# A change to a kernel

A Trainium2 kernel in Tile for eight cores. Each change is traced through the code before it is run; then its result is given, and at the end why.

## The inputs

From the reference program:

~~~python
D_MODEL = 1024
BATCH = 1
SEQ = 1024
DEPTH = 2
N_MIXERS = 2
EXPAND = 2
D_INNER = EXPAND * D_MODEL
CONF_KERNEL = 31
HEADDIM = 64
SSD_HEADS = D_INNER // HEADDIM
SSD_GROUPS = 4
D_STATE = 128
SSD_CONV = 5
CHUNK = 128
SSD_CONV_DIM = D_INNER + 2 * SSD_GROUPS * D_STATE
SSD_IN = D_INNER + SSD_CONV_DIM + 2 * SSD_HEADS
N_CONF_LAYERS = (DEPTH + 1) // 2
N_SSD_LAYERS = DEPTH // 2
EPS = 1e-5
kernel_name = "bidir_conformer_ssd_hybrid"
_drawn_inputs = setup_float32
def setup_float32(seed: int = 0) -> dict:
    key = jax.random.key(0)
    ks = jax.random.split(key, 20)
    f32 = jnp.float32
    NC, NS = N_CONF_LAYERS, N_SSD_LAYERS
    x = jax.random.normal(ks[0], (BATCH, SEQ, D_MODEL), f32)
    norm_w = 1.0 + 0.02 * jax.random.normal(ks[1], (DEPTH, D_MODEL), f32)
    final_norm_w = 1.0 + 0.02 * jax.random.normal(ks[2], (D_MODEL,), f32)
    cm_w_in = jax.random.normal(ks[3], (NC, D_MODEL, 3 * D_INNER), f32) * D_MODEL ** -0.5
    cm_dw_w = jax.random.normal(ks[4], (NC, CONF_KERNEL, D_INNER), f32) * CONF_KERNEL ** -0.5
    cm_dw_b = 0.02 * jax.random.normal(ks[5], (NC, D_INNER), f32)
    cm_ln_w = 1.0 + 0.02 * jax.random.normal(ks[6], (NC, D_INNER), f32)
    cm_ln_b = 0.02 * jax.random.normal(ks[7], (NC, D_INNER), f32)
    cm_w_out = jax.random.normal(ks[8], (NC, D_INNER, D_MODEL), f32) * D_INNER ** -0.5
    ssd_w_in = jax.random.normal(ks[9], (NS, D_MODEL, SSD_IN), f32) * D_MODEL ** -0.5
    ssd_conv_w = jax.random.normal(ks[10], (NS, SSD_CONV, SSD_CONV_DIM), f32) * SSD_CONV ** -0.5
    ssd_conv_b = 0.02 * jax.random.normal(ks[11], (NS, SSD_CONV_DIM), f32)
    u = jax.random.uniform(ks[12], (NS, 2, SSD_HEADS), f32)
    dt0 = jnp.exp(u * (math.log(0.1) - math.log(0.001)) + math.log(0.001))
    ssd_dt_bias = dt0 + jnp.log(-jnp.expm1(-dt0))
    ssd_A_log = jnp.log(jax.random.uniform(ks[13], (NS, 2, SSD_HEADS), f32, 1.0, 16.0))
    ssd_D = 1.0 + 0.1 * jax.random.normal(ks[14], (NS, SSD_HEADS), f32)
    ssd_norm_w = 1.0 + 0.02 * jax.random.normal(ks[15], (NS, D_INNER), f32)
    ssd_w_out = jax.random.normal(ks[16], (NS, D_INNER, D_MODEL), f32) * D_INNER ** -0.5
    return {"x": x, "norm_w": norm_w, "final_norm_w": final_norm_w,
            "cm_w_in": cm_w_in, "cm_dw_w": cm_dw_w, "cm_dw_b": cm_dw_b,
            "cm_ln_w": cm_ln_w, "cm_ln_b": cm_ln_b, "cm_w_out": cm_w_out,
            "ssd_w_in": ssd_w_in, "ssd_conv_w": ssd_conv_w, "ssd_conv_b": ssd_conv_b,
            "ssd_dt_bias": ssd_dt_bias, "ssd_A_log": ssd_A_log, "ssd_D": ssd_D,
            "ssd_norm_w": ssd_norm_w, "ssd_w_out": ssd_w_out}
def setup_float32(seed=0):
    import zlib
    import numpy as np
    out = dict(_drawn_inputs(seed))
    spreads = {}
    factors = {'final_norm_w': 2.783,
     'cm_dw_b': 3.303,
     'cm_ln_w': 5.369,
     'cm_ln_b': 6.457,
     'ssd_conv_b': 2.683,
     'ssd_norm_w': 3.952}
    for name, (base, spread) in spreads.items():
        noise = np.random.default_rng([zlib.crc32(name.encode()), seed]).standard_normal(out[name].shape)
        drawn = base * np.exp(spread * noise) if base else spread * noise
        out[name] = __import__('jax').numpy.asarray(drawn.astype(out[name].dtype))
    for name, factor in factors.items():
        out[name] = (out[name] * factor).astype(out[name].dtype)
    return out
def setup_inputs():
    return {k: jnp.asarray(v).astype(jnp.bfloat16) for k, v in setup_float32(0).items()}
~~~

## The kernel

This version passes the check below. Parts that the changes do not touch are left out, as marked.

~~~python
from contextlib import ExitStack
import concourse.bass as bass
from concourse import mybir
BF = mybir.dt.bfloat16
F32 = mybir.dt.float32
ACT = mybir.ActivationFunctionType
ALU = mybir.AluOpType
ENG = mybir.EngineType
G = [list(range(8))]
EPS = 1e-5
def input_shard_spec():
    return {}
def kernel(tc, ins, outs):
    nc = tc.nc
    x = ins["x"][0]
    out = outs[0][0]
    sdma = nc.sync.dma_start
    gdma = nc.gpsimd.dma_start
    with (
        tc.sbuf_pool(name="const", bufs=1) as cp,
        tc.sbuf_pool(name="big", bufs=1) as bp,
        tc.sbuf_pool(name="work", bufs=2) as wp,
        tc.psum_pool(name="psum", bufs=1) as pp,
        tc.tile_pool(name="dram", bufs=1, space=bass.MemoryType.DRAM) as dp,
        ExitStack() as order,
    ):
        def k4(name, shape):
            return bp.tile(shape, BF, name=name, tag="k4", bufs=7)
        def k2(name, shape):
            return bp.tile(shape, BF, name=name, tag="k2", bufs=10)
        def k8(name, shape):
            return bp.tile(shape, BF, name=name, tag="k8", bufs=4)
        def ps_mm(name="mm"):
            return pp.tile([128, 512], F32, name=name, tag="mm", bufs=4)
        def ps_acc(name="acc"):
            return pp.tile([128, 512], F32, name=name, tag="acc", bufs=2)
        def ps_tp(name="tp"):
            return pp.tile([128, 1024], BF, name=name, tag="tp", bufs=2)
        man = {ENG.SP, ENG.PE, ENG.Activation, ENG.Pool}
        order.enter_context(tc.manual_schedule(engines=man | {ENG.DVE}))
        xt = [k4(f"xt{i}", [128, 2, 1024]) for i in range(4)]
        for i in range(2):
            sdma(out=xt[i][:], in_=x[i * 256:(i + 1) * 256, :].rearrange("(a p) d -> p a d", p=128))
        pid = nc.sync.partition_id()
        grp = pid // 2
        odd = pid % 2
        win = ins["cm_w_in"][0].rearrange("(k p) n -> p k n", p=128)
        wv = [k4(f"w1_{j}", [128, 8, 256]) for j in range(3)]
        for j in range(2):
            sdma(out=wv[j][:], in_=win[:, :, bass.ds(pid * 256 + 2048 * j, 256)])
        for i in range(2, 4):
            sdma(out=xt[i][:], in_=x[i * 256:(i + 1) * 256, :].rearrange("(a p) d -> p a d", p=128))
        sdma(out=wv[2][:], in_=win[:, :, bass.ds(pid * 256 + 4096, 256)])
        dww = cp.tile([32, 256], BF, name="dww")
        nc.vector.memset(dww[:], 0.0)
        sdma(out=dww[0:31, :], in_=ins["cm_dw_w"][0][:, bass.ds(pid * 256, 256)])
        vec = cp.tile([38, 128], BF, name="vec")
        cbias = ins["ssd_conv_b"][0]
        cw = ins["ssd_conv_w"][0]
        rows = lambda v: v.rearrange("(k p) -> k p", p=128)
        sdma(out=vec[0:16, :], in_=rows(ins["cm_ln_w"][0]))
        sdma(out=vec[16:18, :], in_=rows(ins["ssd_norm_w"][0][bass.ds(pid * 256, 256)]))
        sdma(out=vec[18:20, :], in_=rows(ins["cm_dw_b"][0][bass.ds(pid * 256, 256)]))
        sdma(out=vec[20:21, :], in_=rows(cbias[bass.ds(grp * 128 + odd * 512 + 2048, 128)]))
        for b in range(2):
            sdma(out=vec[21 + 5 * b:26 + 5 * b, :], in_=cw[:, bass.ds(pid * 256 + 128 * b, 128)])
        sdma(out=vec[31:36, :], in_=cw[:, bass.ds(grp * 128 + odd * 512 + 2048, 128)])
        sdma(out=vec[36:38, :], in_=rows(cbias[bass.ds(pid * 256, 256)]))
        rowb = cp.tile([128, 5, 4], BF, name="rowb")
        sdma(out=rowb[:, 0:2, :], in_=ins["ssd_dt_bias"][0][:, bass.ds(pid * 4, 4)].partition_broadcast(128))
        sdma(out=rowb[:, 2:4, :], in_=ins["ssd_A_log"][0][:, bass.ds(pid * 4, 4)].partition_broadcast(128))
        sdma(out=rowb[:, 4, :], in_=ins["ssd_D"][0, bass.ds(pid * 4, 4)].partition_broadcast(128))
        warm = cp.tile([128, 512], BF, name="warm")
        nc.vector.memset(warm[:], 0.5)
        def keep_warm(n):
            ps = pp.tile([128, 512], F32, name="wps", tag="tp", bufs=2)
            for _ in range(n):
                nc.tensor.matmul(ps[:], lhsT=warm[:, 0:128], rhs=warm[:], start=True, stop=True)
        keep_warm(15)
        onesf = cp.tile([128, 128], F32, name="onesf")
        nc.gpsimd.memset(onesf[:], 1.0)
        identf = cp.tile([128, 128], F32, name="identf")
        nc.gpsimd.affine_select(out=identf[:], in_=onesf[:], compare_op=ALU.is_equal, fill=0.0, base=0,
                                pattern=[[-1, 128]], channel_multiplier=1)
        ident = cp.tile([128, 128], BF, name="ident")
        nc.vector.tensor_copy(out=ident[:], in_=identf[:])
        mhalf = cp.tile([128, 8], F32, name="mhalf")
        nc.gpsimd.memset(mhalf[:], -0.5)
        vecn = cp.tile([16, 128], BF, name="vecn")
        gdma(out=vecn[:], in_=ins["norm_w"].rearrange("l (k p) -> (l k) p", p=128))
        onemean = cp.tile([128, 1], BF, name="onemean")
        nc.vector.memset(onemean[:], 1.0 / 2048)
        onesb = cp.tile([128, 128], BF, name="onesb")
        nc.vector.memset(onesb[:], 1.0)
        hid = cp.tile([128, 32], BF, name="hid")
# ... lines 96 to 99 left out
        ss = cp.tile([128, 8], F32, name="ss")
        rs = cp.tile([128, 8], F32, name="rs")
        dgx = k2("dgx", [128, 8, 128])
        hnT = [k8(f"hnT{h}", [128, 8, 512]) for h in range(2)]
        def sq_x(i):
            nc.scalar.activation(out=junk[:], in_=xt[i][:, 0, :], func=ACT.Square, accum_out=ss[:, 2 * i:2 * i + 1])
            nc.vector.scalar_tensor_tensor(out=h1[:], in0=xt[i][:, 1, :], scalar=1.0, in1=xt[i][:, 1, :], op0=ALU.mult, op1=ALU.mult,
                                           accum_out=ss[:, 2 * i + 1:2 * i + 2])
        def fin_x(i):
            sl = slice(2 * i, 2 * i + 2)
            nc.vector.tensor_scalar(out=rs[:, sl], in0=ss[:, sl], scalar1=1.0 / 1024, scalar2=EPS, op0=ALU.mult, op1=ALU.add)
            nc.gpsimd.tensor_tensor(out=rs[:, sl], in0=rs[:, sl], in1=mhalf[:, 0:2], op=ALU.pow)
        def dg_x(i):
            for t in (2 * i, 2 * i + 1):
                nc.vector.tensor_scalar(out=dgx[:, t, :], in0=ident[:], scalar1=rs[:, t:t + 1], scalar2=None, op0=ALU.mult)
        junk = wp.tile([128, 1024], BF, name="junk", tag="junk", bufs=1)
        h1 = bp.tile([128, 1024], F32, name="h1")
        def xpose(half):
            for k in range(8):
                ps = ps_mm("tx")
                for t in range(4):
                    i = 4 * half + t
                    nc.tensor.matmul(ps[:, t * 128:(t + 1) * 128], lhsT=xt[i // 2][:, i % 2, k * 128:(k + 1) * 128],
                                     rhs=dgx[:, i, :], start=True, stop=True)
                if k % 2 == 0:
                    nc.vector.tensor_scalar(out=hnT[half][:, k, :], in0=ps[:], scalar1=vn[:, k:k + 1], scalar2=None, op0=ALU.mult)
                else:
                    nc.scalar.activation(out=hnT[half][:, k, :], in_=ps[:], func=ACT.Copy, scale=vn[:, k:k + 1])
        def proj(w, cb, half):
            ps = ps_mm()
            for k in range(8):
                nc.tensor.matmul(ps[:], lhsT=w[:, k, cb * 128:(cb + 1) * 128], rhs=hnT[half][:, k, :], start=(k == 0), stop=(k == 7))
            return ps
# ... lines 133 to 138 left out
        def glu(cb, half, between=None):
            pv = proj(wv[0], cb, half)
            if between:
                between()
            pg = proj(wv[1], cb, half)
            th = wp.tile([128, 512], BF, name="th", tag="th")
            nc.scalar.activation(out=th[:], in_=pg[:], func=ACT.Tanh, scale=0.5)
            nc.vector.scalar_tensor_tensor(out=upad[cb][:, 15 + half * 512:15 + half * 512 + 512], in0=th[:], scalar=1.0,
                                           in1=pv[:], op0=ALU.add, op1=ALU.mult)
# ... lines 148 to 155 left out
        vn = cp.tile([128, 16], F32, name="vn")
# ... lines 157 to 164 left out
        trile = cp.tile([128, 128], F32, name="trile")
        nc.gpsimd.affine_select(out=trile[:], in_=onesf[:], compare_op=ALU.is_ge, fill=0.0, base=0,
                                pattern=[[1, 128]], channel_multiplier=-1)
        trige = cp.tile([128, 128], F32, name="trige")
        nc.gpsimd.affine_select(out=trige[:], in_=onesf[:], compare_op=ALU.is_ge, fill=0.0, base=0,
                                pattern=[[-1, 128]], channel_multiplier=1)
        NEG = -1.0e30
        negm = cp.tile([128, 2, 128], BF, name="negm")
# ... lines 173 to 176 left out
        cst = cp.tile([16, 512], BF, name="cst")
        fzd = dp.tile([2, 33280], BF, name="fzd")
        gxd = dp.tile([8, 16, 128], BF, name="gxd")
        tsel = cp.tile([16, 2, 4], F32, name="tsel")
# ... lines 181 to 185 left out
        zt = wp.tile([128, 520], BF, name="zt", tag="E", bufs=4)
# ... lines 187 to 190 left out
        vc = cp.tile([128, 38], F32, name="vc")
# ... lines 192 to 196 left out
        dwT = cp.tile([128, 2, 32], BF, name="dwT")
        nc.vector.tensor_copy(out=dwT[:], in_=dps[:, 0:64].rearrange("p (a b) -> p a b", a=2))
        dwst = cp.tile([128, 2, 4, 8], BF, name="dwst")
# ... lines 200 to 203 left out
        wd = bp.tile([128, 2, 32, 32], BF, name="wd", tag="k5", bufs=1)
# ... lines 205 to 209 left out
        wo1 = bp.tile([128, 16, 1024], BF, name="wo1", tag="k32", bufs=1)
        wo1src = ins["cm_w_out"][0].rearrange("(k p) n -> p k n", p=128)
        usts = []
        def shift(cb):
            ust = k8(f"ust{cb}", [128, 4, 1032])
            ud = dp.tile([128, 1056], BF, name=f"ud{cb}")
            sdma(out=ud[:], in_=upad[cb][:])
            for q in range(4):
                sdma(out=ust[32 * q:32 * q + 32, :, :], in_=ud[:, 8 * q:8 * q + 1032].rearrange("(g c) t -> c g t", c=32))
            usts.append(ust)
        glu(0, 1)
        xown = bp.tile([128, 1024], BF, name="xown")
        sdma(out=xown[:], in_=x[bass.ds(pid * 128, 128), :])
# ... lines 223 to 226 left out
        wbc = bp.tile([128, 8, 128], BF, name="wbc")
        sdma(out=wbc[:], in_=win2[:, :, bass.ds(grp * 128 + odd * 512 + 4096, 128)])
        wx = bp.tile([128, 8, 256], BF, name="wx")
        sdma(out=wx[:], in_=win2[:, :, bass.ds(pid * 256 + 2048, 256)])
# ... lines 231 to 234 left out
        wzd = bp.tile([128, 8, 264], BF, name="wzd")
        sdma(out=wzd[:, :, 0:256], in_=win2[:, :, bass.ds(pid * 256, 256)])
        for d in range(2):
            sdma(out=wzd[:, :, 256 + 4 * d:260 + 4 * d], in_=win2[:, :, bass.ds(pid * 4 + (5120 + 32 * d), 4)])
        sdma(out=lnr[0:1, :], in_=ins["cm_ln_w"][:, :])
        sdma(out=lnr[1:2, :], in_=ins["cm_ln_b"][:, :])
# ... lines 241 to 249 left out
        def zproj(cb, half):
            pz = proj(wv[2], cb, half)
            nc.scalar.activation(out=zs[cb][:, half * 4:half * 4 + 4, :], in_=pz[:].rearrange("p (s t) -> p s t", s=4), func=ACT.Silu)
        def conv31(cb):
            for half in range(2):
                ps = ps_acc("cv")
                for i in range(8):
                    for cg in range(4):
                        nc.tensor.matmul(ps[32 * cg:32 * cg + 32, :], lhsT=wd[:, cb, cg * 8 + i, :],
                                         rhs=usts[cb][:, cg, half * 512 + i:half * 512 + i + 512],
                                         start=(i == 0), stop=(i == 7), tile_position=(0, 32 * cg))
                nc.scalar.activation(out=us[cb][:, half * 4:half * 4 + 4, :], in_=ps[:].rearrange("p (s t) -> p s t", s=4),
                                     func=ACT.Identity, bias=vc[:, 18 + cb:19 + cb])
# ... lines 263 to 269 left out
        with tc.collective(replica_groups=G, shared_outs=[t[:] for t in zr + ur], sems=4) as cc:
            parts = [(zr[0], zs[0]), (ur[0], us[0]), (ur[1], us[1]), (zr[1], zs[1])]
            incs = [cc.remote_dma_broadcast_einops(r[:], m[:], remote_sem=cc.sems[i], rearrange="R p S t -> S p R t") for i, (r, m) in enumerate(parts)]
            for i, (r, m) in enumerate(parts):
                cc.wait_inc(cc.sems[i], incs[i], acquire=[r[:]])
        wo2 = bp.tile([128, 16, 1024], BF, name="wo2")
        nc.vector.tensor_copy(out=wo2[:, :, 0:1], in_=ur[1][:, 0, 0:16].unsqueeze(2))
# ... lines 277 to 279 left out
        fnw = bp.tile([128, 1024], BF, name="fnw")
        sdma(out=fnw[:], in_=ins["final_norm_w"][:].partition_broadcast(128))
# ... lines 282 to 292 left out
        lst = cp.tile([128, 4], F32, name="lst")
# ... lines 294 to 298 left out
        dgl = cp.tile([128, 128], BF, name="dgl")
        nc.vector.tensor_scalar(out=dgl[:], in0=ident[:], scalar1=lst[:, 3:4], scalar2=None, op0=ALU.mult)
        mrc = cp.tile([128, 128], BF, name="mrc")
# ... lines 302 to 306 left out
        rstd = cp.tile([128, 128], BF, name="rstd")
# ... lines 308 to 310 left out
        mrow = cp.tile([128, 128], BF, name="mrow")
# ... lines 312 to 314 left out
        def ln_mm(cb, q):
            sl = slice(4 * q, 4 * q + 4)
            yt = wp.tile([128, 4, 128], BF, name="yt", tag="yt")
# ... lines 318 to 324 left out
            sg = wp.tile([128, 4, 128], BF, name="sg", tag="sg")
# ... lines 326 to 330 left out
        def wo_mm(n, i):
            cb, r = i // 8, i % 8
            nc.tensor.matmul(po[n][:], lhsT=gT[:, cb, r, :], rhs=wo1[:, 2 * r + cb, n * 512:(n + 1) * 512], start=(i == 0), stop=(i == 15))
        h1b = k2("h1b", [128, 1024])
        hs = [k2(f"hs{n}", [128, 4, 128]) for n in range(2)]
        sq = cp.tile([128, 2], F32, name="sq")
        def h1_out(n):
            ns = slice(n * 512, (n + 1) * 512)
            nc.vector.tensor_tensor(out=h1b[:, ns], in0=po[n][:], in1=xown[:, ns], op=ALU.add)
            nc.vector.tensor_tensor(out=h1[:, ns], in0=po[n][:], in1=xown[:, ns], op=ALU.add)
            nc.scalar.activation(out=junk[:, 0:512], in_=h1[:, ns], func=ACT.Square, accum_out=sq[:, n:n + 1])
        def h1_t(n):
            tp = ps_tp("tph")
            for k in range(4):
                nc.tensor.transpose(tp[:, k * 128:(k + 1) * 128], h1b[:, (4 * n + k) * 128:(4 * n + k + 1) * 128], ident[:])
            nc.vector.tensor_tensor(out=hs[n][:], in0=tp[:, 0:512].rearrange("p (k t) -> p k t", k=4),
                                    in1=vn[:, 8 + 4 * n:12 + 4 * n].unsqueeze(2).broadcast_to([128, 4, 128]), op=ALU.mult)
# ... lines 348 to 357 left out
        rsm = cp.tile([128, 1], F32, name="rsm")
        nc.vector.tensor_tensor(out=rsm[:], in0=sq[:, 0:1], in1=sq[:, 1:2], op=ALU.add)
        nc.vector.tensor_scalar(out=rsm[:], in0=rsm[:], scalar1=1.0 / 1024, scalar2=EPS, op0=ALU.mult, op1=ALU.add)
        hr = [k8(f"hr{n}", [128, 8, 4, 128]) for n in range(2)]
        rsall = cp.tile([128, 8, 1], F32, name="rsall")
        rs1 = cp.tile([128, 1], F32, name="rs1")
        with tc.collective(replica_groups=G, shared_outs=[hr[0][:], hr[1][:], rsall[:]], sems=3) as cc:
            n0 = cc.remote_dma_broadcast_einops(hr[0][:], hs[0][:], remote_sem=cc.sems[0], repeat="R p k t -> S p R k t")
            n1 = cc.remote_dma_broadcast_einops(hr[1][:], hs[1][:], remote_sem=cc.sems[1], repeat="R p k t -> S p R k t")
            nc.gpsimd.tensor_tensor(out=rs1[:], in0=rsm[:], in1=mhalf[:, 0:1], op=ALU.pow)
            n2 = cc.remote_dma_broadcast_einops(rsall[:], rs1[:], remote_sem=cc.sems[2], repeat="R p f -> S p R f")
            cc.wait_inc(cc.sems[0], n0, acquire=[hr[0][:]])
            cc.wait_inc(cc.sems[1], n1, acquire=[hr[1][:]])
            cc.wait_inc(cc.sems[2], n2, acquire=[rsall[:]])
        rowf = cp.tile([128, 20], F32, name="rowf")
        nc.vector.tensor_copy(out=rowf[:], in_=rowb[:].rearrange("p a b -> p (a b)"))
        dg = bp.tile([128, 3, 5, 128], BF, name="dg", tag="k5", bufs=1)
        for b in range(3):
            for t in range(5):
                col = 21 + 5 * b + t
                nc.vector.tensor_scalar(out=dg[:, b, t, :], in0=ident[:], scalar1=vc[:, col:col + 1], scalar2=None, op0=ALU.mult)
        DI = bp.tile([128, 4, 128], BF, name="DI")
        for h in range(4):
            nc.vector.tensor_scalar(out=DI[:, h, :], in0=ident[:], scalar1=rowf[:, 16 + h:17 + h], scalar2=None, op0=ALU.mult)
        zg = k4("zg", [128, 8, 256])
        rawx = k4("rawx", [128, 2, 1028])
        rawb = k2("rawb", [128, 1028])
        for b in range(2):
            nc.vector.memset(rawx[:, b, 0:2], 0.0)
            nc.vector.memset(rawx[:, b, 1026:1028], 0.0)
        nc.vector.memset(rawb[:, 0:2], 0.0)
        nc.vector.memset(rawb[:, 1026:1028], 0.0)
        jb = [(half, ps_acc("pb")) for half in range(2)]
        def pj(job, n):
            half, ps = job
            for k in range(4):
                nc.tensor.matmul(ps[:], lhsT=wbc[:, 4 * n + k, :], rhs=hr[n][:, half * 4:half * 4 + 4, k, :],
                                 start=(n == 0 and k == 0), stop=(n == 1 and k == 3))
        dtr = cp.tile([128, 2, 8, 4], F32, name="dtr")
        def zmm(c, ps, n):
            for k in range(4):
                nc.tensor.matmul(ps[:, 0:264], lhsT=hr[n][:, c, k, :], rhs=wzd[:, 4 * n + k, :],
                                 start=(n == 0 and k == 0), stop=(n == 1 and k == 3))
        def zout(c, ps):
            nc.vector.scalar_tensor_tensor(out=dtr[:, :, c, :], in0=ps[:, 256:264].rearrange("p (d j) -> p d j", d=2),
                                           scalar=rsall[:, c, :], in1=rowf[:, 0:8].rearrange("p (d j) -> p d j", d=2), op0=ALU.mult, op1=ALU.add)
            nc.scalar.activation(out=zg[:, c, :], in_=ps[:, 0:256], func=ACT.Silu, scale=rsall[:, c, :])
        FX = [k8(f"FX{d}", [128, 8, 512]) for d in range(2)]
        GX = k4("GX", [128, 16, 128])
        for d in range(2):
            nc.gpsimd.memset(FX[d][:], 0.0)
        nc.gpsimd.memset(GX[:], 0.0)
        nc.gpsimd.memset(GX[0:16], 1.0)
        for job in jb:
            pj(job, 0)
        pz = [ps_mm("pz") for c in range(4)]
        for c in range(4):
# ... lines 415 to 420 left out
            zmm(c, ps, 0)
            zmm(c, ps, 1)
            zout(c, ps)
        for job in jb:
            pj(job, 1)
        rsb = k2("rsb", [128, 1024])
        for half in range(2):
            pr = pp.tile([128, 512], F32, name="pr", tag="tp", bufs=2)
            for t in range(4):
                c = 4 * half + t
                dr = wp.tile([128, 128], BF, name="dr", tag="dr", bufs=2)
                nc.vector.tensor_scalar(out=dr[:], in0=ident[:], scalar1=rsall[:, c, :], scalar2=None, op0=ALU.mult)
                nc.tensor.matmul(pr[:, t * 128:(t + 1) * 128], lhsT=onesb[:], rhs=dr[:], start=True, stop=True)
            nc.scalar.activation(out=rsb[:, half * 512:(half + 1) * 512], in_=pr[:], func=ACT.Copy)
        for half, ps in jb:
            nc.vector.tensor_tensor(out=rawb[:, 2 + half * 512:514 + half * 512], in0=ps[:], in1=rsb[:, half * 512:(half + 1) * 512], op=ALU.mult)
        dt2 = dtr[:].rearrange("p d c j -> p (d c j)")
        tmp = cp.tile([128, 64], F32, name="tmp")
        dtv = cp.tile([128, 64], F32, name="dtv")
        lndt = cp.tile([128, 64], F32, name="lndt")
        av = cp.tile([128, 64], F32, name="av")
        arow = cp.tile([128, 8], F32, name="arow")
        dum = cp.tile([128, 1], F32, name="dum")
        def v4(t):
            return t[:].rearrange("p (d c j) -> p d c j", d=2, c=8)
        nc.vector.scalar_tensor_tensor(out=tmp[:], in0=dt2, scalar=-1.0, in1=dt2, op0=ALU.mult, op1=ALU.min)
        nc.scalar.activation(out=arow[:], in_=rowf[:, 8:16], func=ACT.Exp)
        nc.scalar.activation(out=tmp[:], in_=tmp[:], func=ACT.Exp)
        nc.scalar.activation(out=tmp[:], in_=tmp[:], func=ACT.Ln, bias=1.0)
        nc.vector.scalar_tensor_tensor(out=dtv[:], in0=dt2, scalar=0.0, in1=tmp[:], op0=ALU.max, op1=ALU.add)
        nc.vector.tensor_scalar(out=arow[:], in0=arow[:], scalar1=-1.0, scalar2=None, op0=ALU.mult)
        for d in range(2):
            nc.vector.tensor_tensor(out=v4(av)[:, d], in0=v4(dtv)[:, d], in1=arow[:, 4 * d:4 * d + 4].unsqueeze(1).broadcast_to([128, 8, 4]), op=ALU.mult)
        nc.vector.tensor_scalar(out=tmp[:], in0=dtv[:], scalar1=1e-30, scalar2=None, op0=ALU.max)
        nc.scalar.activation(out=lndt[:], in_=tmp[:], func=ACT.Ln)
        def xproj(b, half):
            ps = ps_mm("px")
            for k in range(8):
                nc.tensor.matmul(ps[:], lhsT=wx[:, k, b * 128:(b + 1) * 128], rhs=hr[k // 4][:, half * 4:half * 4 + 4, k % 4, :],
                                 start=(k == 0), stop=(k == 7))
            nc.vector.tensor_tensor(out=rawx[:, b, 2 + half * 512:514 + half * 512], in0=ps[:], in1=rsb[:, half * 512:(half + 1) * 512], op=ALU.mult)
        xproj(0, 0)
        bown = k2("bown", [128, 1024])
        for half in range(2):
            ps = ps_acc("cv5")
            for t in range(5):
                nc.tensor.matmul(ps[:], lhsT=dg[:, 2, t, :], rhs=rawb[:, half * 512 + t:half * 512 + t + 512], start=(t == 0), stop=(t == 4))
            nc.scalar.activation(out=bown[:, half * 512:(half + 1) * 512], in_=ps[:], func=ACT.Silu, bias=vc[:, 20:21])
        late = bp.tile([128, 16, 1024], BF, name="late", tag="k32", bufs=1)
        bcall = late[:, 0:8, :]
        Hin = late[:, 8:12, :].rearrange("p a (b d e) -> p (a b) d e", b=2, d=2)
        Mall = late[:, 12:16, :].rearrange("p a (b t) -> p (a b) t", b=2)
        for d in range(2):
            nc.gpsimd.memset(Hin[:, 0 if d == 0 else 7, d, :], 0.0)
        with tc.collective(replica_groups=G, shared_outs=[bcall], sems=1) as cc:
            n0 = cc.remote_dma_broadcast_einops(bcall, bown[:], remote_sem=cc.sems[0], repeat="R p t -> S p R t")
            cc.wait_inc(cc.sems[0], n0, acquire=[bcall])
        pf = ps_mm("pf")
        for d in range(2):
            nc.tensor.matmul(pf[:, 32 * d:32 * d + 32], lhsT=(trile if d == 0 else trige)[:], rhs=av[:, 32 * d:32 * d + 32], start=True, stop=True)
        pt = ps_mm("pt")
        nc.tensor.matmul(pt[:, 0:64], lhsT=onesf[:], rhs=av[:], start=True, stop=True)
        Fc = cp.tile([128, 64], F32, name="Fc")
        nc.vector.tensor_copy(out=Fc[:], in_=pf[:, 0:64])
        Gc = cp.tile([128, 64], F32, name="Gc")
        nc.vector.tensor_tensor(out=Gc[:], in0=lndt[:], in1=Fc[:], op=ALU.subtract)
        fhl = cp.tile([128, 2, 128], BF, name="fhl")
        for i, src in enumerate((Fc, Gc)):
            nc.vector.tensor_copy(out=fhl[:, i, 0:64], in_=src[:])
            nc.vector.tensor_tensor(out=fhl[:, i, 64:128], in0=src[:], in1=fhl[:, i, 0:64], op=ALU.subtract)
        wst = cp.tile([128, 64], F32, name="wst")
        nc.vector.tensor_tensor(out=wst[:], in0=pt[:, 0:64], in1=Gc[:], op=ALU.add)
        nc.scalar.activation(out=wst[:], in_=wst[:], func=ACT.Exp)
        dec = cp.tile([128, 64], F32, name="dec")
        nc.scalar.activation(out=dec[:], in_=pt[:, 0:64], func=ACT.Exp)
        expF = cp.tile([128, 64], F32, name="expF")
        nc.scalar.activation(out=expF[:], in_=Fc[:], func=ACT.Exp)
        xch = k4("xch", [128, 2, 1024])
        def convx(b, half):
            ps = ps_acc("cv5x")
            for t in range(5):
                nc.tensor.matmul(ps[:], lhsT=dg[:, b, t, :], rhs=rawx[:, b, half * 512 + t:half * 512 + t + 512], start=(t == 0), stop=(t == 4))
            nc.scalar.activation(out=xch[:, b, half * 512:(half + 1) * 512], in_=ps[:], func=ACT.Silu, bias=vc[:, 36 + b:37 + b])
        xproj(0, 1)
        xproj(1, 0)
        ptr = ps_tp("ptr")
        for i in range(2):
            nc.tensor.transpose(ptr[:, i * 128:(i + 1) * 128], fhl[:, i, :], ident[:])
        FG = cp.tile([128, 2, 128], BF, name="FG")
        nc.vector.tensor_copy(out=FG[:], in_=ptr[:, 0:256].rearrange("p (a b) -> p a b", a=2))
        for q in range(2):
            sdma(out=fzd[q, :].rearrange("(h w) -> h w", w=8320)[:, 0:8192].rearrange("h (c n) -> c h n", n=512)[:, :, 0:128],
                 in_=FG[64 * q:64 * q + 64, 0, :])
            sdma(out=gxd[4 * q:4 * q + 4].rearrange("h c s -> c h s"), in_=FG[64 * q:64 * q + 64, 1, :])
        for d in range(2):
            sdma(out=FX[d][8:16], in_=cst[8:16, :].unsqueeze(1).broadcast_to([8, 8, 512]))
            for q in range(2):
                sdma(out=FX[d][4 * q:4 * q + 4], in_=fzd[q, 0:32768].rearrange("(h c n) -> h c n", h=4, n=512)[:, 8 * d:8 * d + 8, :])
            if d == 0:
                sdma(out=GX[8:16, :, :], in_=gxd[:])
        xproj(1, 1)
        for b in range(2):
            for half in range(2):
                convx(b, half)
        nc.scalar.activation(out=dum[:], in_=onesf[:, 0:1], func=ACT.Exp)
        xtm = k4("xtm", [128, 8, 256])
        bcT = k4("bcT", [128, 2, 1024])
        vpid = nc.vector.partition_id()
        vgrp = vpid // 2
        nc.vector.tensor_copy(out=bcT[:], in_=bcall[:, bass.ds(vgrp * 2, 2), :])
        btm = k2("btm", [128, 8, 128])
        cbs = k2("cbs", [128, 8, 128])
        xw = [k4(f"xw{d}", [128, 8, 4, 64]) for d in range(2)]
        def expo(c):
            Ed = []
            for d in range(2):
                pD = ps_mm("pD")
                nc.tensor.matmul(pD[:], lhsT=ident[:], rhs=negm[:, d, :].unsqueeze(1).broadcast_to([128, 4, 128]), start=True, stop=False)
                nc.tensor.matmul(pD[:], lhsT=GX[:, 8 * d + c, :], rhs=FX[d][:, c, :], start=False, stop=True)
                E = wp.tile([128, 512], BF, name="E", tag="E", bufs=4)
                nc.scalar.activation(out=E[:], in_=pD[:], func=ACT.Exp)
                Ed.append(E)
            nc.vector.tensor_tensor(out=Mall[:, c], in0=Ed[0][:], in1=Ed[1][:], op=ALU.add)
        def cbmm(half):
            pcb = pp.tile([128, 512], F32, name="pcb", tag="tp", bufs=2)
            for i in range(4):
                cs = slice((4 * half + i) * 128, (4 * half + i + 1) * 128)
                nc.tensor.matmul(pcb[:, i * 128:(i + 1) * 128], lhsT=bcT[:, 0, cs], rhs=bcT[:, 1, cs], start=True, stop=True)
            nc.scalar.activation(out=cbs[:, 4 * half:4 * half + 4, :], in_=pcb[:].rearrange("p (a t) -> p a t", a=4), func=ACT.Copy)
        def mmul(c):
            M = Mall[:, c].rearrange("p (h t) -> p h t", h=4)
            nc.vector.tensor_tensor(out=M, in0=M, in1=cbs[:, c, :].unsqueeze(1).broadcast_to([128, 4, 128]), op=ALU.mult)
        def xtr(cs):
            tpx = ps_tp("tpx")
            for i, c in enumerate(cs):
                for b in range(2):
                    o = i * 256 + b * 128
                    nc.tensor.transpose(tpx[:, o:o + 128], xch[:, b, c * 128:(c + 1) * 128], ident[:])
            for i, c in enumerate(cs):
                if i % 2 == 0:
                    nc.vector.tensor_copy(out=xtm[:, c, :], in_=tpx[:, i * 256:(i + 1) * 256])
                else:
                    nc.scalar.activation(out=xtm[:, c, :], in_=tpx[:, i * 256:(i + 1) * 256], func=ACT.Copy)
        def xwm(step):
            for d, eng in ((0, nc.vector), (1, nc.gpsimd)):
                c = step if d == 0 else 7 - step
                o = 32 * d + 4 * c
                eng.tensor_tensor(out=xw[d][:, c], in0=xtm[:, c, :].rearrange("p (h e) -> p h e", h=4),
                                  in1=wst[:, o:o + 4].unsqueeze(2).broadcast_to([128, 4, 64]), op=ALU.mult)
        def state(step):
            ps = ps_acc("sS")
            for d in range(2):
                c = step if d == 0 else 7 - step
                cn = c + 1 if d == 0 else c - 1
                o = 32 * d + 4 * c
                reg = ps[:, d * 256:(d + 1) * 256]
                nc.tensor.matmul(reg, lhsT=btm[:, c, :], rhs=xw[d][:, c].rearrange("p h e -> p (h e)"), start=True, stop=(step == 0))
                if step > 0:
                    dh = wp.tile([128, 4, 64], BF, name="dh", tag="dh", bufs=2)
                    nc.gpsimd.tensor_tensor(out=dh[:], in0=Hin[:, c, d, :].rearrange("p (h e) -> p h e", h=4),
                                            in1=dec[:, o:o + 4].unsqueeze(2).broadcast_to([128, 4, 64]), op=ALU.mult)
                    nc.tensor.matmul(reg, lhsT=ident[:], rhs=dh[:].rearrange("p h e -> p (h e)"), start=False, stop=True)
                nc.scalar.activation(out=Hin[:, cn, d, :], in_=reg, func=ACT.Copy)
        ysd = k4("ysd", [128, 8, 2, 128])
        ysum = cp.tile([128, 8], F32, name="ysum")
        def outp(c):
            cs = slice(c * 128, (c + 1) * 128)
            M = Mall[:, c].rearrange("p (h t) -> p h t", h=4)
            pyo = ps_mm("pyo")
            nc.tensor.matmul(pyo[:], lhsT=bcT[:, 1, cs], rhs=Hin[:, c].rearrange("p d e -> p (d e)"), start=True, stop=True)
            pyd = ps_acc("pyd")
            for h in range(4):
                hs_ = slice(h * 64, (h + 1) * 64)
                nc.tensor.matmul(pyd[:, hs_], lhsT=DI[:, h, :], rhs=xtm[:, c, hs_], start=True, stop=False)
                nc.tensor.matmul(pyd[:, hs_], lhsT=M[:, h, :], rhs=xtm[:, c, hs_], start=False, stop=True)
            yo = wp.tile([128, 2, 4, 64], F32, name="yo", tag="yo")
            nc.vector.tensor_tensor(out=yo[:], in0=pyo[:].rearrange("p (d h e) -> p d h e", d=2, h=4),
                                    in1=v4(expF)[:, :, c, :].unsqueeze(3).broadcast_to([128, 2, 4, 64]), op=ALU.mult)
            y2 = wp.tile([128, 256], F32, name="y2", tag="y2")
            nc.gpsimd.tensor_tensor(out=y2[:], in0=yo[:, 0].rearrange("p h e -> p (h e)"), in1=yo[:, 1].rearrange("p h e -> p (h e)"), op=ALU.add)
            y3 = wp.tile([128, 256], BF, name="y3", tag="y3")
            nc.vector.tensor_tensor(out=y3[:], in0=y2[:], in1=pyd[:, 0:256], op=ALU.add)
            yg = wp.tile([128, 256], BF, name="yg", tag="yg")
            nc.vector.tensor_tensor(out=yg[:], in0=y3[:], in1=zg[:, c, :], op=ALU.mult)
            jk = wp.tile([128, 256], BF, name="jk", tag="jk", bufs=1)
            nc.scalar.activation(out=jk[:], in_=yg[:], func=ACT.Square, accum_out=ysum[:, c:c + 1])
            return yg
        def ytr(c, yg):
            pyt = ps_tp("pyt")
            for b in range(2):
                nc.tensor.transpose(pyt[:, b * 128:(b + 1) * 128], yg[:, b * 128:(b + 1) * 128], ident[:])
            for b in range(2):
                nc.scalar.activation(out=ysd[:, c, b, :], in_=pyt[:, b * 128:(b + 1) * 128], func=ACT.Copy, scale=snw[:, b:b + 1])
        pend = []
        def out_step(c):
            pend.append((c, outp(c)))
            if len(pend) > 1:
                ytr(*pend.pop(0))
        expo(3)
        xtr((0, 7, 1, 6))
        tpb = ps_tp("tpb")
        for c in range(8):
            nc.tensor.transpose(tpb[:, c * 128:(c + 1) * 128], bcT[:, 0, c * 128:(c + 1) * 128], ident[:])
        nc.vector.tensor_copy(out=btm[:], in_=tpb[:].rearrange("p (c t) -> p c t", c=8))
        xwm(0)
        xwm(1)
        xtr((2, 5, 3, 4))
        expo(4)
        xwm(2)
        cbmm(0)
        cbmm(1)
        for step in range(3, 7):
            xwm(step)
        ops = {"S": state, "E": expo, "M": mmul, "O": out_step}
        for op in "S0 M3 M4 E2 M2 S1 E5 M5 S2 E1 M1 S3 O3 E6 M6 S4 O4 E0 M0 S5 O2 E7 M7 S6 O5 O1 O6 O0 O7".split():
            ops[op[0]](int(op[1]))
        ytr(*pend.pop(0))
        yr = k4("yr", [128, 8, 2, 128])
        ysr = cp.tile([128, 8], F32, name="ysr")
        with tc.collective(replica_groups=G, shared_outs=[yr[:], ysr[:]], sems=2) as cc:
            n0 = cc.remote_dma_broadcast_einops(yr[:], ysd[:], remote_sem=cc.sems[0], rearrange="R p S c t -> S p R c t")
            n1 = cc.remote_dma_broadcast_einops(ysr[:].unsqueeze(2), ysum[:].unsqueeze(2), remote_sem=cc.sems[1], rearrange="R p S t -> S p R t")
            cc.wait_inc(cc.sems[0], n0, acquire=[yr[:]])
            cc.wait_inc(cc.sems[1], n1, acquire=[ysr[:]])
        yrf = yr[:].rearrange("p r c t -> p (r c) t")
        po = [ps_acc(f"pq{n}") for n in range(2)]
        for n in range(2):
            for s in range(16):
                nc.tensor.matmul(po[n][:], lhsT=yrf[:, s, :], rhs=wo2[:, s, n * 512:(n + 1) * 512], start=(s == 0), stop=(s == 15))
        t2 = cp.tile([128, 4], F32, name="t2")
        nc.vector.reduce_sum(out=t2[:, 0:1], in_=ysr[:], axis=mybir.AxisListType.X)
        nc.vector.tensor_scalar(out=t2[:, 0:1], in0=t2[:, 0:1], scalar1=1.0 / 2048, scalar2=EPS, op0=ALU.mult, op1=ALU.add)
        nc.gpsimd.tensor_tensor(out=t2[:, 1:2], in0=t2[:, 0:1], in1=mhalf[:, 0:1], op=ALU.pow)
        sq3 = cp.tile([128, 2], F32, name="sq3")
        hw = bp.tile([128, 512], F32, name="hw", tag="k2", bufs=10)
        ob = k2("ob", [128, 1024])
        for n in range(2):
            ns = slice(n * 512, (n + 1) * 512)
            nc.vector.scalar_tensor_tensor(out=h1[:, ns], in0=po[n][:], scalar=t2[:, 1:2], in1=h1[:, ns], op0=ALU.mult, op1=ALU.add)
            nc.scalar.activation(out=junk[:, 0:512], in_=h1[:, ns], func=ACT.Square, accum_out=sq3[:, n:n + 1])
            if n == 0:
                nc.gpsimd.tensor_tensor(out=hw[:], in0=h1[:, ns], in1=fnw[:, ns], op=ALU.mult)
        nc.vector.tensor_tensor(out=t2[:, 2:3], in0=sq3[:, 0:1], in1=sq3[:, 1:2], op=ALU.add)
        nc.vector.tensor_scalar(out=t2[:, 2:3], in0=t2[:, 2:3], scalar1=1.0 / 1024, scalar2=EPS, op0=ALU.mult, op1=ALU.add)
        nc.gpsimd.tensor_tensor(out=t2[:, 3:4], in0=t2[:, 2:3], in1=mhalf[:, 0:1], op=ALU.pow)
        nc.vector.scalar_tensor_tensor(out=ob[:, 512:1024], in0=h1[:, 512:1024], scalar=t2[:, 3:4], in1=fnw[:, 512:1024], op0=ALU.mult, op1=ALU.mult)
        nc.scalar.activation(out=ob[:, 0:512], in_=hw[:], func=ACT.Copy, scale=t2[:, 3:4])
        oall = late[:, 0:8, :]
        with tc.collective(replica_groups=G, shared_outs=[oall], sems=1) as cc:
            n0 = cc.remote_dma_broadcast_einops(oall, ob[:], remote_sem=cc.sems[0], repeat="R p f -> S p R f")
            cc.wait_inc(cc.sems[0], n0, acquire=[oall])
        sdma(out=out.rearrange("(r p) f -> p r f", p=128), in_=oall)
~~~

## The check

Each version is built for the chip and then run in the instruction-level simulator with its race detector on. The run must end, and the outputs must be finite and agree with the reference within bounds. A version can fail by a data race, a semaphore race, a deadlock, NaN or inf, wrong values, a read of memory that it has not written, or a refusal by the build. The simulator fills memory that was never written with NaN and refuses most reads of bytes that still belong to an earlier tile. Tile gives a tile its slot at its first write; tiles of one tag take their slots in the order in which the code first writes them, while other ready work may be reordered; a deadlock over slots is found when the kernel is built.

## Change 1, to the kernel above

~~~diff
--- before.py
+++ after.py
@@ -1,6 +1,7 @@
 from contextlib import ExitStack
 import concourse.bass as bass
 from concourse import mybir
+from concourse.replica_groups import PhysicalAddress, get_dma_mask_from_physical, logical_to_physical_core_id
 BF = mybir.dt.bfloat16
 F32 = mybir.dt.float32
 ACT = mybir.ActivationFunctionType
@@ -408,6 +409,8 @@
             nc.gpsimd.memset(FX[d][:], 0.0)
         nc.gpsimd.memset(GX[:], 0.0)
         nc.gpsimd.memset(GX[0:16], 1.0)
+        for d in range(2):
+            sdma(out=FX[d][8:16], in_=cst[8:16, :].unsqueeze(1).broadcast_to([8, 8, 512]))
         for job in jb:
             pj(job, 0)
         pz = [ps_mm("pz") for c in range(4)]
@@ -421,19 +424,6 @@
             zmm(c, ps, 0)
             zmm(c, ps, 1)
             zout(c, ps)
-        for job in jb:
-            pj(job, 1)
-        rsb = k2("rsb", [128, 1024])
-        for half in range(2):
-            pr = pp.tile([128, 512], F32, name="pr", tag="tp", bufs=2)
-            for t in range(4):
-                c = 4 * half + t
-                dr = wp.tile([128, 128], BF, name="dr", tag="dr", bufs=2)
-                nc.vector.tensor_scalar(out=dr[:], in0=ident[:], scalar1=rsall[:, c, :], scalar2=None, op0=ALU.mult)
-                nc.tensor.matmul(pr[:, t * 128:(t + 1) * 128], lhsT=onesb[:], rhs=dr[:], start=True, stop=True)
-            nc.scalar.activation(out=rsb[:, half * 512:(half + 1) * 512], in_=pr[:], func=ACT.Copy)
-        for half, ps in jb:
-            nc.vector.tensor_tensor(out=rawb[:, 2 + half * 512:514 + half * 512], in0=ps[:], in1=rsb[:, half * 512:(half + 1) * 512], op=ALU.mult)
         dt2 = dtr[:].rearrange("p d c j -> p (d c j)")
         tmp = cp.tile([128, 64], F32, name="tmp")
         dtv = cp.tile([128, 64], F32, name="dtv")
@@ -453,28 +443,25 @@
             nc.vector.tensor_tensor(out=v4(av)[:, d], in0=v4(dtv)[:, d], in1=arow[:, 4 * d:4 * d + 4].unsqueeze(1).broadcast_to([128, 8, 4]), op=ALU.mult)
         nc.vector.tensor_scalar(out=tmp[:], in0=dtv[:], scalar1=1e-30, scalar2=None, op0=ALU.max)
         nc.scalar.activation(out=lndt[:], in_=tmp[:], func=ACT.Ln)
+        for job in jb:
+            pj(job, 1)
+        rsb = k2("rsb", [128, 1024])
+        for half in range(2):
+            pr = pp.tile([128, 512], F32, name="pr", tag="tp", bufs=2)
+            for t in range(4):
+                c = 4 * half + t
+                dr = wp.tile([128, 128], BF, name="dr", tag="dr", bufs=2)
+                nc.vector.tensor_scalar(out=dr[:], in0=ident[:], scalar1=rsall[:, c, :], scalar2=None, op0=ALU.mult)
+                nc.tensor.matmul(pr[:, t * 128:(t + 1) * 128], lhsT=onesb[:], rhs=dr[:], start=True, stop=True)
+            nc.scalar.activation(out=rsb[:, half * 512:(half + 1) * 512], in_=pr[:], func=ACT.Copy)
+        for half, ps in jb:
+            nc.vector.tensor_tensor(out=rawb[:, 2 + half * 512:514 + half * 512], in0=ps[:], in1=rsb[:, half * 512:(half + 1) * 512], op=ALU.mult)
         def xproj(b, half):
             ps = ps_mm("px")
             for k in range(8):
                 nc.tensor.matmul(ps[:], lhsT=wx[:, k, b * 128:(b + 1) * 128], rhs=hr[k // 4][:, half * 4:half * 4 + 4, k % 4, :],
                                  start=(k == 0), stop=(k == 7))
             nc.vector.tensor_tensor(out=rawx[:, b, 2 + half * 512:514 + half * 512], in0=ps[:], in1=rsb[:, half * 512:(half + 1) * 512], op=ALU.mult)
-        xproj(0, 0)
-        bown = k2("bown", [128, 1024])
-        for half in range(2):
-            ps = ps_acc("cv5")
-            for t in range(5):
-                nc.tensor.matmul(ps[:], lhsT=dg[:, 2, t, :], rhs=rawb[:, half * 512 + t:half * 512 + t + 512], start=(t == 0), stop=(t == 4))
-            nc.scalar.activation(out=bown[:, half * 512:(half + 1) * 512], in_=ps[:], func=ACT.Silu, bias=vc[:, 20:21])
-        late = bp.tile([128, 16, 1024], BF, name="late", tag="k32", bufs=1)
-        bcall = late[:, 0:8, :]
-        Hin = late[:, 8:12, :].rearrange("p a (b d e) -> p (a b) d e", b=2, d=2)
-        Mall = late[:, 12:16, :].rearrange("p a (b t) -> p (a b) t", b=2)
-        for d in range(2):
-            nc.gpsimd.memset(Hin[:, 0 if d == 0 else 7, d, :], 0.0)
-        with tc.collective(replica_groups=G, shared_outs=[bcall], sems=1) as cc:
-            n0 = cc.remote_dma_broadcast_einops(bcall, bown[:], remote_sem=cc.sems[0], repeat="R p t -> S p R t")
-            cc.wait_inc(cc.sems[0], n0, acquire=[bcall])
         pf = ps_mm("pf")
         for d in range(2):
             nc.tensor.matmul(pf[:, 32 * d:32 * d + 32], lhsT=(trile if d == 0 else trige)[:], rhs=av[:, 32 * d:32 * d + 32], start=True, stop=True)
@@ -495,14 +482,33 @@
         nc.scalar.activation(out=dec[:], in_=pt[:, 0:64], func=ACT.Exp)
         expF = cp.tile([128, 64], F32, name="expF")
         nc.scalar.activation(out=expF[:], in_=Fc[:], func=ACT.Exp)
+        xproj(0, 0)
+        bown = k2("bown", [128, 1024])
+        for half in range(2):
+            ps = ps_acc("cv5")
+            for t in range(5):
+                nc.tensor.matmul(ps[:], lhsT=dg[:, 2, t, :], rhs=rawb[:, half * 512 + t:half * 512 + t + 512], start=(t == 0), stop=(t == 4))
+            nc.scalar.activation(out=bown[:, half * 512:(half + 1) * 512], in_=ps[:], func=ACT.Silu, bias=vc[:, 20:21])
+        late = bp.tile([128, 16, 1024], BF, name="late", tag="k32", bufs=1)
+        bcT = k4("bcT", [128, 2, 1024])
+        Hin = late[:, 8:12, :].rearrange("p a (b d e) -> p (a b) d e", b=2, d=2)
+        Mall = late[:, 12:16, :].rearrange("p a (b t) -> p (a b) t", b=2)
+        for d in range(2):
+            nc.gpsimd.memset(Hin[:, 0 if d == 0 else 7, d, :], 0.0)
+        with tc.collective(replica_groups=G, shared_outs=[bcT[:]], sems=1, alternate_barrier_sems=True) as cc:
+            for arm in tc.SwitchCoreId([ENG.Pool], n=128):
+                for to in (arm.logical ^ 1, int(arm.logical)):
+                    phys = logical_to_physical_core_id(to, arm.node_id_4)
+                    pa = PhysicalAddress.from_phys(phys, node_id=arm.node_id_4)
+                    cc.remote_dma(bcT[:, arm.logical % 2, :], bown[:], remote_sem=cc.sems[0], pid=pa.pnc, routing_id=pa.rid,
+                                  dma_engine_mask=get_dma_mask_from_physical(arm.pa.phys, phys))
+            cc.wait_inc(cc.sems[0], 32, acquire=[bcT[:]])
         xch = k4("xch", [128, 2, 1024])
         def convx(b, half):
             ps = ps_acc("cv5x")
             for t in range(5):
                 nc.tensor.matmul(ps[:], lhsT=dg[:, b, t, :], rhs=rawx[:, b, half * 512 + t:half * 512 + t + 512], start=(t == 0), stop=(t == 4))
             nc.scalar.activation(out=xch[:, b, half * 512:(half + 1) * 512], in_=ps[:], func=ACT.Silu, bias=vc[:, 36 + b:37 + b])
-        xproj(0, 1)
-        xproj(1, 0)
         ptr = ps_tp("ptr")
         for i in range(2):
             nc.tensor.transpose(ptr[:, i * 128:(i + 1) * 128], fhl[:, i, :], ident[:])
@@ -513,21 +519,18 @@
                  in_=FG[64 * q:64 * q + 64, 0, :])
             sdma(out=gxd[4 * q:4 * q + 4].rearrange("h c s -> c h s"), in_=FG[64 * q:64 * q + 64, 1, :])
         for d in range(2):
-            sdma(out=FX[d][8:16], in_=cst[8:16, :].unsqueeze(1).broadcast_to([8, 8, 512]))
             for q in range(2):
                 sdma(out=FX[d][4 * q:4 * q + 4], in_=fzd[q, 0:32768].rearrange("(h c n) -> h c n", h=4, n=512)[:, 8 * d:8 * d + 8, :])
             if d == 0:
                 sdma(out=GX[8:16, :, :], in_=gxd[:])
+        xproj(0, 1)
+        xproj(1, 0)
         xproj(1, 1)
         for b in range(2):
             for half in range(2):
                 convx(b, half)
         nc.scalar.activation(out=dum[:], in_=onesf[:, 0:1], func=ACT.Exp)
         xtm = k4("xtm", [128, 8, 256])
-        bcT = k4("bcT", [128, 2, 1024])
-        vpid = nc.vector.partition_id()
-        vgrp = vpid // 2
-        nc.vector.tensor_copy(out=bcT[:], in_=bcall[:, bass.ds(vgrp * 2, 2), :])
         btm = k2("btm", [128, 8, 128])
         cbs = k2("cbs", [128, 8, 128])
         xw = [k4(f"xw{d}", [128, 8, 4, 64]) for d in range(2)]
@@ -567,20 +570,27 @@
                 o = 32 * d + 4 * c
                 eng.tensor_tensor(out=xw[d][:, c], in0=xtm[:, c, :].rearrange("p (h e) -> p h e", h=4),
                                   in1=wst[:, o:o + 4].unsqueeze(2).broadcast_to([128, 4, 64]), op=ALU.mult)
+        sbw = [bp.tile([128, 256], BF, name=f"sbw{i}", tag="sbw", bufs=3) for i in range(7)]
         def state(step):
             ps = ps_acc("sS")
             for d in range(2):
                 c = step if d == 0 else 7 - step
+                nc.tensor.matmul(ps[:, d * 256:(d + 1) * 256], lhsT=btm[:, c, :], rhs=xw[d][:, c].rearrange("p h e -> p (h e)"), start=True, stop=True)
+            for d, eng in ((0, nc.vector), (1, nc.gpsimd)):
+                c = step if d == 0 else 7 - step
                 cn = c + 1 if d == 0 else c - 1
                 o = 32 * d + 4 * c
-                reg = ps[:, d * 256:(d + 1) * 256]
-                nc.tensor.matmul(reg, lhsT=btm[:, c, :], rhs=xw[d][:, c].rearrange("p h e -> p (h e)"), start=True, stop=(step == 0))
-                if step > 0:
-                    dh = wp.tile([128, 4, 64], BF, name="dh", tag="dh", bufs=2)
-                    nc.gpsimd.tensor_tensor(out=dh[:], in0=Hin[:, c, d, :].rearrange("p (h e) -> p h e", h=4),
-                                            in1=dec[:, o:o + 4].unsqueeze(2).broadcast_to([128, 4, 64]), op=ALU.mult)
-                    nc.tensor.matmul(reg, lhsT=ident[:], rhs=dh[:].rearrange("p h e -> p (h e)"), start=False, stop=True)
-                nc.scalar.activation(out=Hin[:, cn, d, :], in_=reg, func=ACT.Copy)
+                src = ps[:, d * 256:(d + 1) * 256]
+                if step == 0:
+                    nc.scalar.activation(out=Hin[:, cn, d, :], in_=src, func=ACT.Copy)
+                    continue
+                if d == 1:
+                    nc.scalar.activation(out=sbw[step][:], in_=src, func=ACT.Copy)
+                    src = sbw[step][:]
+                dh = wp.tile([128, 256], BF, name=f"dh{d}", tag=f"dh{d}", bufs=1)
+                eng.tensor_tensor(out=dh[:].rearrange("p (h e) -> p h e", h=4), in0=Hin[:, c, d, :].rearrange("p (h e) -> p h e", h=4),
+                                  in1=dec[:, o:o + 4].unsqueeze(2).broadcast_to([128, 4, 64]), op=ALU.mult)
+                eng.tensor_tensor(out=Hin[:, cn, d, :], in0=dh[:], in1=src, op=ALU.add)
         ysd = k4("ysd", [128, 8, 2, 128])
         ysum = cp.tile([128, 8], F32, name="ysum")
         def outp(c):
@@ -616,23 +626,22 @@
             pend.append((c, outp(c)))
             if len(pend) > 1:
                 ytr(*pend.pop(0))
-        expo(3)
-        xtr((0, 7, 1, 6))
         tpb = ps_tp("tpb")
         for c in range(8):
             nc.tensor.transpose(tpb[:, c * 128:(c + 1) * 128], bcT[:, 0, c * 128:(c + 1) * 128], ident[:])
         nc.vector.tensor_copy(out=btm[:], in_=tpb[:].rearrange("p (c t) -> p c t", c=8))
+        expo(3)
+        xtr((0, 7, 1, 6))
         xwm(0)
         xwm(1)
+        expo(4)
         xtr((2, 5, 3, 4))
-        expo(4)
-        xwm(2)
+        for step in range(2, 7):
+            xwm(step)
         cbmm(0)
         cbmm(1)
-        for step in range(3, 7):
-            xwm(step)
         ops = {"S": state, "E": expo, "M": mmul, "O": out_step}
-        for op in "S0 M3 M4 E2 M2 S1 E5 M5 S2 E1 M1 S3 O3 E6 M6 S4 O4 E0 M0 S5 O2 E7 M7 S6 O5 O1 O6 O0 O7".split():
+        for op in "S0 M3 S1 M4 E2 S2 M2 E5 S3 M5 E1 S4 O3 M1 O4 S5 E6 M6 O2 S6 O5 E0 M0 O1 E7 M7 O6 O0 O7".split():
             ops[op[0]](int(op[1]))
         ytr(*pend.pop(0))
         yr = k4("yr", [128, 8, 2, 128])
@@ -665,8 +674,30 @@
         nc.gpsimd.tensor_tensor(out=t2[:, 3:4], in0=t2[:, 2:3], in1=mhalf[:, 0:1], op=ALU.pow)
         nc.vector.scalar_tensor_tensor(out=ob[:, 512:1024], in0=h1[:, 512:1024], scalar=t2[:, 3:4], in1=fnw[:, 512:1024], op0=ALU.mult, op1=ALU.mult)
         nc.scalar.activation(out=ob[:, 0:512], in_=hw[:], func=ACT.Copy, scale=t2[:, 3:4])
-        oall = late[:, 0:8, :]
-        with tc.collective(replica_groups=G, shared_outs=[oall], sems=1) as cc:
-            n0 = cc.remote_dma_broadcast_einops(oall, ob[:], remote_sem=cc.sems[0], repeat="R p f -> S p R f")
-            cc.wait_inc(cc.sems[0], n0, acquire=[oall])
-        sdma(out=out.rearrange("(r p) f -> p r f", p=128), in_=oall)
+        oa = late[:, 8:11, :]
+        oc = [late[:, 11 + 2 * n:13 + 2 * n, :].rearrange("p a (b f) -> p (a b) f", b=2) for n in range(2)]
+        sdma(out=out[0:128, :], in_=ob[:])
+        with tc.collective(replica_groups=G, shared_outs=[oa, oc[0], oc[1]], sems=3) as cc:
+            for step in range(3):
+                for arm in tc.SwitchCoreId([ENG.Pool], n=128):
+                    me = arm.logical % 8
+                    peers = [logical_to_physical_core_id(arm.logical - me + r, arm.node_id_4) for r in range(8)]
+                    masks = [get_dma_mask_from_physical(p, peers[0]) for p in peers]
+                    to = PhysicalAddress.from_phys(peers[0], node_id=arm.node_id_4)
+                    dest = dict(remote_sem=cc.sems[step], pid=to.pnc, routing_id=to.rid, dma_engine_mask=masks[me])
+                    mine = range(1, 4) if step == 0 else range(4, 8)
+                    if me == 0:
+                        if step == 0:
+                            cc.wait_entry_barrier(synchronizes=[oa])
+                        cc.wait_inc(cc.sems[step], sum(masks[r].bit_count() for r in mine), acquire=[oa if step == 0 else oc[step - 1]])
+                    elif me in mine:
+                        if step == 0:
+                            cc.remote_dma(oa[:, me - 1, :], ob[:], **dest)
+                        else:
+                            cc.remote_dma(oc[step - 1][:, me - 4, :], ob[:, (step - 1) * 512:step * 512], **dest)
+                    elif step == 0:
+                        cc.wait_entry_barrier(synchronizes=[oa])
+                if step == 0:
+                    sdma(out=out[128:512, :].rearrange("(r p) f -> p r f", p=128), in_=oa)
+                else:
+                    sdma(out=out[512:1024, (step - 1) * 512:step * 512].rearrange("(r p) f -> p r f", p=128), in_=oc[step - 1])
~~~

### Trace

1. Hunks in order.
   - An import of physical-address helpers.
   - `FX[d][8:16]` loads from `cst` move up behind the FX memsets.
   - `pj(job, 1)`, `rsb`, `pr`, `rawb` move below `lndt`.
   - `xproj(0, 0)`, `bown` and `late` move below `expF`.
   - The eight-way `bcall` gather becomes a pairwise send into `bcT` (k4, 2 x 1024 bf16), one semaphore, wait 32, with `alternate_barrier_sems=True`.
   - `xproj(0, 1)` and `xproj(1, 0)` move below the F/G transfers.
   - The `vgrp` copy goes.
   - `state` adds the decayed state on Vector and Pool instead of in PSUM, with new tags `sbw` (3), `dh0` and `dh1` (1 each).
   - The prologue and the operation string are reordered.
   - The last gather becomes sends to core 0 into `late[:, 8:15]`, three semaphores.

2. Early FX load: is its source written? `nc.gpsimd.memset(FX[d][:], 0.0)` stands before it, and the later `FX[d][4 * q:4 * q + 4]` loads touch partitions 0..7, disjoint from 8..15. The fill of `cst` lies among left-out lines; its allocation is far above and no moved line fills it. Tile orders load after memset, and nothing on the sync queue ahead of the load depends on a later sync transfer.

3. Moved `pj`. Two `acc` banks stay open from `pj(job, 0)` to the `rawb` multiply. Does another `acc` tile want a bank in between? The printed lines between are `zmm` into `mm` tiles, `zout` reading them, the dt chain in SBUF, and the moved `pj(job, 1)`, `rsb` and `pr` lines, with `pr` in `tp` tiles; lines 415 to 420 are left out. The next printed `acc` tiles are `cv5`, behind both `rawb` writes. Each job has its own bank, so its `start` clears only its own bits. `rsb` is written before `xproj(0, 0)`, and `rawb` before `cv5`. Order is kept.

4. `bcT` contents. The old copy took `bcall[:, vgrp*2]` and the next row, that is the even core's and the odd core's `bown`. Core 0 now writes row 0 on cores 1 and 0; core 1 writes row 1 on cores 0 and 1; core 5 writes row 1 on 4 and 5; core 7 on 6 and 7. Each core therefore gets row 0 from its even member (B) and row 1 from its odd member (C), as `cbmm` and `tpb` read them. Both rows are 128 x 1024, the shape of `bown`.

5. The count: two sends reach each core, and the wait is 32, hence 16 increments each. The Trainium skill's DMA page says a transfer's completion semaphore counts participating engines up to 16. Whether `get_dma_mask_from_physical` gives 16 bits for the same core and for its pair partner is not printed. The final gather computes `bit_count()` over longer distances, so masks can be narrower there. A narrower pair mask would hang here; nothing shown makes it narrower, so this remains a residual risk.

6. Barrier semaphores. A core now leaves this exchange with only its partner's data, so it can reach the `yr` barrier while another pair is still in this one. Can its increment satisfy the wrong wait? The preceding `hr` exchange and following `yr` exchange use the default set; this one asks for alternates. Any core at `bcT` has data from all eight from `hr`, so all had passed that barrier. For `yr` to the last gather, each core waits for all eight again, so all have passed the `yr` barrier. The two sets separate the overlap.

7. k4 slots, seven. The seven `xt` and `w1` tiles are followed in first-write order by `zg`, `rawx`, `GX`, `bcT`, `xch`, `xtm`, `xw0`: seven. Then `xw1` needs a slot; `rawx` has ended at `convx`. `ysd` needs another; `xch` ended at the second `xtr`. `yr` comes after all `expo` calls, when `GX` has ended, and `xw0` and `xw1` end at S6. Moving `bcT` ahead makes no tile wait for one that is released only by its own successor. Any k4 tiles in left-out lines precede these uses.

8. `state` operands. At step 0, Activation copies both halves. At step 1, d=0: Vector computes `dh` from `Hin[:,1,0]`, then adds PSUM `src`: one PSUM input. At d=1, Activation first copies PSUM to `sbw[1]`; Pool reads only SBUF, so the PSUM page's ban on Pool access is met. Step 3 uses chunks 3 and 4, step 6 chunks 6 and 1, writing 7 and 0. Both matmuls use `start=True` on disjoint columns; the second clears bits but keeps the first half's data, as that page states, and nothing accumulates afterwards. Vector and Activation touch one bank; Tile serializes that pair. `sbw[0]` is never written, so takes no slot. `sbw` reuse at step 4 waits for Pool's step 1 add; no cycle.

   Does consecutive Pool work through `dh1` cross cores? Each element stays in its partition, and Tile inserts waits besides.

9. New string. O(c) needs S(c-1), S(6-c) and M(c). O3 follows S2, S3, M3; O4 follows S3, S2, M4; O2 follows S1, S4, M2; O5 follows S4, S1, M5; O1 follows S0, S5, M1; O6 follows S5, S0, M6; O0 and O7 follow S6 and their M. Every M follows its E, and both `cbmm` calls precede M3. `tpb` writes `btm` before S0, and xwm 0..6 all precede it. xwm(2) needs chunks 2 and 5 and xwm(3) needs 3 and 4; both follow `xtr((2, 5, 3, 4))`.

10. Rounding: d=1 rounds the chunk state to bf16 before the add. `Hin` was already bf16 and `dh` too, so one extra small rounding is added.

11. Last gather shapes. `oa` is rows 8..10 for cores 1..3, to output rows 128..511. `oc[0]` is rows 11,12 seen as 4 x 512, `oc[1]` rows 13,14; `me - 4` runs 0..3, giving rows 512..1023, columns split 0:512 and 512:1024. Core 0 sends its own `ob` to rows 0..127. Counts match the same masks the senders use.

12. These bytes overlay `Hin` and `Mall`. Can a sender overwrite core 0 too early? Every core's `ob` depends on `yr` from core 0, whose `ysd` depends on core 0's last `outp` matmuls. All three regions are also in `shared_outs`, and cores 4..7 take the entry wait at step 0 before their sends. Only `oa` is named in `synchronizes`, but the dependence through `yr` covers `oc`.

13. On cores 1..7 the sync stores still read `oa` and `oc`. Are those bytes written? `Hin` has c=0 and c=7 from memsets, the rest from S0..S6, and `Mall` all eight chunks, so they are finite and belong to `late`. Those cores' outputs are not the result, since their `out[0:128]` is their own rows. The gather is thus deliberate for core 0; which core is compared is not printed. If all were compared, values would be wrong.

14. Space: `dh` keeps 1024 bytes in all, `sbw` adds 1536 per partition; the total cannot be formed.

15. Weighing: no certain fault follows. The riskiest access is the partner's write into `bcT`, closed by `cc.wait_inc(cc.sems[0], 32, acquire=[bcT[:]])` given full masks. Residual risks are the constant 32 and outputs outside core 0. The forecast is a pass.

Verdict before the run: it passes the check (chance of passing: 73 in 100).

### Result

The version passed the check.

## Why change 1 passed

A near version read memory that it had not written, or went out of bounds:

~~~text
concourse.bass_interp.WorkerFailure: Worker process crashed during simulation: 2 (exit code 1), 3 (exit code 1), 4 (exit code 1), 5 (exit code 1), 6 (exit code 1), 7 (exit code 1), 8 (exit code 1)
Worker 2 raised RuntimeError: Attempt to read data for sbuf tensor late_1152 (id: 125) accessed memory that's potentially conflicting with
- wo1_421 (line 211, id: 47)
(The other workers' errors are in this exception's `raised`, and on stderr.)
~~~

From that version to this one:

~~~diff
--- before.py
+++ after.py
@@ -675,6 +675,6 @@
         nc.vector.scalar_tensor_tensor(out=ob[:, 512:1024], in0=h1[:, 512:1024], scalar=t2[:, 3:4], in1=fnw[:, 512:1024], op0=ALU.mult, op1=ALU.mult)
         nc.scalar.activation(out=ob[:, 0:512], in_=hw[:], func=ACT.Copy, scale=t2[:, 3:4])
-        oa = late[:, 0:3, :]
-        oc = [late[:, 3 + 2 * n:5 + 2 * n, :].rearrange("p a (b f) -> p (a b) f", b=2) for n in range(2)]
+        oa = late[:, 8:11, :]
+        oc = [late[:, 11 + 2 * n:13 + 2 * n, :].rearrange("p a (b f) -> p (a b) f", b=2) for n in range(2)]
         sdma(out=out[0:128, :], in_=ob[:])
         with tc.collective(replica_groups=G, shared_outs=[oa, oc[0], oc[1]], sems=3) as cc:
~~~

The easiest place to break is the final gather. Its landing buffers exist only on core 0 as data, yet every core runs `sdma(out=out[128:512, :]...in_=oa)` and the two `oc` stores. On cores other than 0 nothing is sent into `oa` or `oc`, so those reads need bytes that `late` itself has already written there.

In this version `oa = late[:, 8:11, :]` lies in `Hin` (rows 8 to 11), and `oc` takes rows 11 to 14: the last row of `Hin` and three rows of `Mall` (12 to 15). The two memsets and S0 to S6 fill `Hin`; E0 to E7 fill `Mall`. All are written locally on every core before the gather.

The near version used rows 0 to 2 and 3 to 6. Those rows held `bcall` in the old kernel; with the exchange now landing in `bcT`, no line before the gather's sends to core 0 writes `late[:, 0:8, :]`. `late` shares tag `k32`, `bufs=1`, with `wo1`, so the bytes there still belong to `wo1`. The message says exactly that: a read of `late_1152` conflicting with `wo1_421`. It lists workers 2 to 8, seven of them; likely these are the seven cores that receive nothing, with worker numbers counted from 1.

On a chip. No chip run of this version is shown, and a pass in the simulator leaves that open.

The trace in hindsight. The forecast was right. Step 13 decided it: it asked whether cores 1 to 7 read written bytes and answered with the memsets, S0 to S6 and the eight chunks of `Mall`. It did not mention that rows 0 to 7 are now unwritten, which is what the near version shows.

Step 11's rows for `oc` stand when recounted: 11 + 2n to 13 + 2n gives 11,12 and 13,14. Step 7 is false in its order: `rawx` and `GX` are first written by their memsets, before `zout` first writes `zg`, so the order begins `rawx`, `GX`, `zg`. Its count of seven slots does not change by this.

Step 5 rested on unprinted masks; the pass shows in the simulator that the count of 32 is met. Step 13's doubt about which core's output is compared is settled to this extent: stale values in the other cores' stores did not fail the check. Steps 2, 3 and 7 leaned on left-out lines.

To carry over. When a buffer's old producer is removed and later code reuses part of that buffer, check on every core, receivers and non-receivers alike, that each row still read has been written under the current tile's name.
